# A change to a kernel

A Trainium2 kernel in raw Bass for eight cores. Each change is traced through the code before it is run; then its result is given, and at the end why.

## The inputs

From the reference program:

~~~python
D_MODEL = 1024
BATCH = 8
SEQ = 2048
DEPTH = 1
DEC_BATCH = 32
DEC_SEQ = 32
PAST_LEN = 4096
CHUNK = 64
D_CONV = D_MODEL
D_POOL = D_MODEL
CONV_W = 3
POOL_WINDOWS = (2, 4, 8, 16)
N_POOL_GROUPS = len(POOL_WINDOWS)
POOL_GW = D_POOL // N_POOL_GROUPS
POOL_HIST = max(POOL_WINDOWS) - 1
PLE_DIM = 256
N_IN_COLS = 4 * D_CONV + 2 * D_POOL + 2 * D_MODEL
EPS = 1e-6
kernel_name = "gated_conv_pool_streaming_encoder_step"
def setup_inputs(seed: int = 0) -> dict:
    key = jax.random.key(seed)
    ks = jax.random.split(key, 20)
    f32 = jnp.float32
    nrm = lambda k, shape, scale: jax.random.normal(k, shape, f32) * scale
    return {
        "x_prompt": nrm(ks[0], (BATCH, SEQ, D_MODEL), 1.0),
        "x_sample": nrm(ks[1], (DEC_BATCH, DEC_SEQ, D_MODEL), 1.0),
        "p_prompt": nrm(ks[2], (DEPTH, BATCH, SEQ, PLE_DIM), 1.0),
        "p_sample": nrm(ks[3], (DEPTH, DEC_BATCH, DEC_SEQ, PLE_DIM), 1.0),
        "cache_conv": nrm(ks[4], (DEPTH, DEC_BATCH, CONV_W - 1, D_CONV), 1.0),
        "state_pool": nrm(ks[5], (DEPTH, DEC_BATCH, POOL_HIST, D_POOL), 1.0),
        "g_pre": 1.0 + nrm(ks[6], (DEPTH, D_MODEL), 0.05),
        "w_in": nrm(ks[7], (DEPTH, D_MODEL, N_IN_COLS), D_MODEL ** -0.5),
        "conv_w": nrm(ks[8], (DEPTH, CONV_W, D_CONV), CONV_W ** -0.5),
        "conv_b": nrm(ks[9], (DEPTH, D_CONV), 0.02),
        "w_grp": nrm(ks[10], (DEPTH, N_POOL_GROUPS, POOL_GW, POOL_GW), POOL_GW ** -0.5),
        "pool_scale": 1.0 + nrm(ks[11], (DEPTH, D_POOL), 0.05),
        "w_a_out": nrm(ks[12], (DEPTH, D_CONV, D_MODEL), D_CONV ** -0.5),
        "w_b_out": nrm(ks[13], (DEPTH, D_POOL, D_MODEL), D_POOL ** -0.5),
        "w_o": nrm(ks[14], (DEPTH, D_MODEL, D_MODEL), D_MODEL ** -0.5),
        "g_post": 1.0 + nrm(ks[15], (DEPTH, D_MODEL), 0.05),
        "w_ple": nrm(ks[16], (DEPTH, PLE_DIM, D_MODEL), PLE_DIM ** -0.5),
        "w_pgate": nrm(ks[17], (DEPTH, D_MODEL, D_MODEL), D_MODEL ** -0.5),
    }
~~~

## The kernel

This version passes the check below. Parts that the changes do not touch are left out, as marked.

~~~python
from contextlib import ExitStack
import numpy as np
import concourse.bass as bass
import concourse.mybir as mybir
from concourse.bass_utils import run_bass_kernel_spmd
F32 = mybir.dt.float32
BF16 = mybir.dt.bfloat16
AF = mybir.ActivationFunctionType
ALU = mybir.AluOpType
ENGS = ('pe', 'act', 'dve', 'pool', 'sp')
N_CORES = 8
D = 1024
EPS = 1e-6
WINS = (2, 4, 8, 16)
S_XA, S_BA, S_CA, S_ZA, S_XB, S_ZB, S_GA, S_GB = range(8)
SECS = (S_XA, S_CA, S_BA, S_ZA, S_ZB)
LAT = 0.12
DMA_RATE = 0.30
DMA_LEAD = 1.3
SW_LEAD = 2.3
DMA_START = 2.6
DMA_TAIL = 0.7
MM = 0.2157
def mm_us(n):
    return n / 2400.0 + 0.0025
def act_us(n, ptrs=0):
    return 0.19 + n / 1200.0 + 0.09 * ptrs
def dve_us(n):
    return 0.16 + n / 960.0
def chain_us(n):
    return 0.31 + n / 960.0
def pool_us(n):
    return 0.25 + n * 0.00205
class Region:
    __slots__ = ('name', 'lastw', 'since')
    def __init__(self, name):
        self.name = name
        self.lastw = []
        self.since = []
class Slot:
    __slots__ = ('ap', 'gate', 'owner', 'past', 'name')
    def __init__(self, ap, name, gate=()):
        self.ap = ap
        self.name = name
        self.gate = list(gate)
        self.owner = None
        self.past = []
class Buf:
    __slots__ = ('pools', 'slot', 'left', 'every', 'reg')
    def __init__(self, pools, name):
        self.pools = pools
        self.slot = None
        self.left = 0
        self.every = []
        self.reg = Region(name)
    @property
    def ap(self):
        return self.slot.ap
class Op:
    __slots__ = ('eng', 'emit', 'dur', 'key', 'deps', 'opens', 'bufs', 'dma', 'sem', 'users', 'missing',
                 'ready', 'done', 'at', 'clk', 'know', 'waits', 'tag', 'seq', 'hold', 'out')
class Plan:
    def __init__(self):
        self.all = []
        self.now = 0.0
        self.seqs = {}
        self.filler = None
        self.filler_until = 0.0
    def op(self, eng, emit, dur, key, ins=(), outs=(), opens=(), dma=None, sem=None, after=(), tag='', seq=None, hold=0.0, out=False):
        o = Op()
        o.eng, o.emit, o.dur, o.key, o.dma, o.sem, o.tag = eng, emit, dur, key, dma, sem, tag
        o.opens = list(opens)
        o.users, o.missing, o.ready, o.done, o.at = [], 0, 0.0, None, None
# ... lines 74 to 108 left out
    def schedule(self):
        for o in self.all:
            for y in o.deps:
                y.users.append(o)
            o.missing = len(o.deps)
        ready = {e: [] for e in ENGS}
        free = {'pe': 1.3, 'act': 1.3, 'dve': 1.1, 'pool': 1.0, 'sp': 0.3}
        order = {e: [] for e in ENGS}
        rings = {'sp': [], 'act': [], 'pool': []}
        events = []
        left = len(self.all)
        now = 0.0
        dma_t = 0.0
        def arrive(o):
            ready[o.eng].append(o)
            ready[o.eng].sort(key=lambda z: z.key)
# ... lines 125 to 127 left out
        def finish(o, t):
# ... lines 129 to 135 left out
            for u in o.users:
                u.missing -= 1
                if u.missing == 0:
                    if u.hold:
                        events.append((now + u.hold, len(events), u, None))
                    else:
                        arrive(u)
        turn = {}
        def place(o):
            if o.seq is not None and o.seq[1] != turn.get(o.seq[0], 0):
                return False
            got = []
            for b in o.opens:
                if b.slot is not None:
                    continue
                pick = None
                for pool in b.pools:
                    for s in pool:
                        if s.owner is None and all(g.done is not None for g in s.gate):
                            if pick is None or (s.past[-1].at if s.past else -1.0) < (pick.past[-1].at if pick.past else -1.0):
                                pick = s
                    if pick is not None:
                        break
                if pick is None:
                    for b2, s in got:
                        s.owner = None
                        b2.slot = None
                    return False
                pick.owner = b
                b.slot = pick
                got.append((b, pick))
            for b, s in got:
                o.deps = o.deps + s.past + s.gate
                if o.dma is not None and o.sem is None:
                    o.sem = s.name
            if o.seq is not None:
                turn[o.seq[0]] = o.seq[1] + 1
            return True
        def ring_step(t):
            nonlocal dma_t
            while True:
                heads = [r for r in rings.values() if r and r[0][0] <= dma_t + 1e-9]
                nxt = [r[0][0] for r in rings.values() if r and r[0][0] > dma_t + 1e-9]
                if not heads:
                    if nxt and min(nxt) <= t:
                        dma_t = min(nxt)
                        continue
                    dma_t = t
                    return
                rate = DMA_RATE / len(heads)
                end = min([dma_t + r[0][1] / rate for r in heads] + nxt + [t])
                for r in heads:
                    r[0][1] -= rate * (end - dma_t)
                dma_t = end
                for r in heads:
                    if r[0][1] <= 1e-6:
                        o = r.pop(0)[2]
                        events.append((end + DMA_TAIL, len(events), o, False))
                if end >= t - 1e-12:
                    return
        def ring_next():
            heads = [r for r in rings.values() if r and r[0][0] <= dma_t + 1e-9]
            nxt = [r[0][0] for r in rings.values() if r and r[0][0] > dma_t + 1e-9]
            if heads:
                rate = DMA_RATE / len(heads)
                return min([dma_t + r[0][1] / rate for r in heads] + nxt)
            return min(nxt) if nxt else None
        while left:
            moved = True
            while moved:
                moved = False
                for e in ENGS:
                    if free[e] > now + 1e-9:
                        continue
                    for i, o in enumerate(ready[e][:40]):
                        if place(o):
                            ready[e].pop(i)
                            o.at = now
                            order[e].append(o)
                            free[e] = now + o.dur
                            if o.dma is None:
                                events.append((now + o.dur + LAT, len(events), o, True))
                            else:
                                rings[e].append([max(now + o.dur + (SW_LEAD if e == 'pool' else DMA_LEAD), DMA_START), o.dma, o])
                            left -= 1
                            moved = True
                            break
                    else:
                        if e == 'pe' and self.filler is not None and now < self.filler_until and self.filler_dep.done is not None:
                            o = self.op('pe', self.filler, 0.45 if now < 9.0 else 0.23, 1e6, after=[self.filler_dep], tag='fill')
                            self.all.pop()
                            o.at = now
                            order[e].append(o)
                            free[e] = now + o.dur
                            self.filler_buf.every.append(o)
                            events.append((now + o.dur + LAT, len(events), o, True))
                            moved = True
            times = [f for f in free.values() if f > now + 1e-9] + [ev[0] for ev in events if ev[0] > now + 1e-9]
            rn = ring_next()
            if rn is not None:
                times.append(max(rn, now + 1e-6))
            if not times:
                if left:
                    stuck = [(e, o.tag, o.key) for e in ENGS for o in ready[e][:6]]
                    raise RuntimeError(f"stuck at {now}: {stuck}")
                break
            now = min(times)
            ring_step(now)
            due = sorted([ev for ev in events if ev[0] <= now + 1e-9], key=lambda z: z[0:2])
# ... lines 245 to 253 left out
        every = [o for e in ENGS for o in order[e]]
        pos = {id(o): n for e in ENGS for n, o in enumerate(order[e])}
        every.sort(key=lambda o: (o.at, pos[id(o)]))
        cnt = {}
        known = {e: {} for e in ENGS}
        for o in every:
# ... lines 260 to 268 left out
            for v, y in sorted(ds.values(), key=lambda z: -z[1].at):
# ... lines 270 to 276 left out
                kn[c] = v
            if o.dma is None:
                c, inc = o.eng, 1
            else:
                c, inc = o.sem, 16
            cnt[c] = cnt.get(c, 0) + inc
            o.clk = (c, cnt[c])
            o.know = dict(kn)
        self.cnt = cnt
    def out_sems(self):
        last = {}
        for o in self.order['sp']:
            if o.out:
                last[o.sem] = o.at
        return sorted(last, key=last.get)
    def emit_all(self, nc, stack):
        sems = {c: stack.enter_context(nc.semaphore("s_" + c)) for c in self.cnt}
        block = stack.enter_context(nc.Block())
        names = {'pe': 'tensor', 'act': 'scalar', 'dve': 'vector', 'pool': 'gpsimd', 'sp': 'sync'}
        for eng in ENGS:
            def body(e, eng=eng):
                for o in self.order[eng]:
                    for c, v in o.waits:
                        e.wait_ge(sems[c], v)
                    sem = sems[o.clk[0]]
                    inc = 16 if o.dma is not None else 1
                    o.emit(e, lambda ins, sem=sem, inc=inc: ins.then_inc(sem, inc))
                if eng == 'sp':
                    for c in self.out_sems():
                        e.wait_ge(sems[c], self.cnt[c])
# ... lines 307 to 310 left out
def build_program():
    nc = bass.Bass("TRN2", target_bir_lowering=False)
    def din(name, shape):
        return nc.dram_tensor(name, shape, F32, kind="ExternalInput").ap()
    def dout(name, shape):
        return nc.dram_tensor(name, shape, F32, kind="ExternalOutput").ap()
# ... lines 317 to 332 left out
    wfold = nc.dram_tensor("wfold", [8 * 128, D], BF16, kind="Internal").ap()
    P = Plan()
    OP = P.op
    st = ExitStack()
    with st:
        def sb(name, shape, dt):
            return st.enter_context(nc.sbuf_tensor(name, shape, dt))
        def pool(name, n, shape, dt):
            return [Slot(sb(f"{name}{i}", shape, dt), f"{name}{i}") for i in range(n)]
# ... lines 342 to 368 left out
        def f32slots(t, n, name, gate=()):
            v = t[:].bitcast(F32)
            return [Slot(v[:, i * 1024:(i + 1) * 1024], f"{name}{i}", gate) for i in range(n)]
        banks = [Slot(st.enter_context(nc.psum_tensor(f"ps{b}", [128, 512], F32)), f"ps{b}") for b in range(8)]
# ... lines 373 to 375 left out
        p_wh = []
        p_hq = [Slot(t[:, jj, 0:1024], f"hq{n}{jj}") for n, t in enumerate((vT, qT)) for jj in (6, 7)]
        p_x = f32slots(wo_, 4, "xs") + f32slots(wpg_, 4, "xt")
        p_A = pool("tA", 3, [128, 512], F32)
# ... lines 380 to 389 left out
        R = {}
        def res(name):
            if name not in R:
                R[name] = Region(name)
            return R[name]
        def bank():
            return Buf([banks], "bank")
        idf = Buf([p_s], "idf")
        def f_idf(e, d):
            d(e.memset(idf.ap[:, 0:128], 1.0))
        OP('pool', f_idf, 0.2, -30.9, opens=[idf], tag='idf')
        def f_idf2(e, d):
            d(e.affine_select(out=idf.ap[:, 128:256], in_=idf.ap[:, 0:128], pattern=[[-1, 128]],
                              compare_op=ALU.is_equal, fill=0.0, base=0, channel_multiplier=1))
# ... lines 404 to 408 left out
        def f_c(e, d):
            e.memset(epsc[:], EPS)
            d(e.memset(mhalf[:], -0.5))
# ... lines 412 to 418 left out
        def warm(n):
            def f(e, d):
                ins = None
                for _ in range(n):
                    ins = e.matmul(wb.ap[:, 0:128], lhsT=ident_b[:], rhs=ident_b[:], start=True, stop=True)
                d(ins)
            return f
# ... lines 426 to 428 left out
        for half in range(2):
# ... lines 430 to 432 left out
            for b in range(2 if half == 0 else 3):
# ... lines 434 to 436 left out
                k.N = 128 if k.samp else 512
                k.rel = b * 512
                k.tok = 2048 if k.samp else half * 1024 + b * 512
                k.tiles = []
                for t in range(k.N // 128):
                    tl = Blk()
                    tl.blk = k
                    tl.rel = k.rel + t * 128
                    tl.row = k.tok + t * 128
                    tl.gi = tl.row // 128
                    k.tiles.append(tl)
                info.blocks.append(k)
            info.tiles = [t for k in info.blocks for t in k.tiles]
            halves.append(info)
        H1, H2 = halves
        def hreg(tl):
            return res(f"h_{tl.gi}")
        def areg(name, j, k):
            return res(f"{name}_{j}_{k.half}_{k.b}")
        T0 = 11.0
        PU = 6 * 8 * MM
        SU = 6 * 8 * mm_us(128)
# ... lines 459 to 466 left out
        def norm(tl, key, key_load, pe_tr, load_after=(), hbs=None, hold=0.0, loaded=None):
# ... lines 468 to 472 left out
            else:
                x = Buf([p_x], f"x{gi}")
                o = OP('sp', lambda e, d: d(e.dma_start(out=x.ap, in_=xd[tl.row:tl.row + 128, :])), 0.42, key_load, opens=[x], dma=0.524,
                       after=load_after, tag=f'ldx{gi}', seq='x' if gi < 8 else None)
            tl.load = o
# ... lines 478 to 483 left out
            for h in range(2):
# ... lines 485 to 488 left out
                norm_ops.append(o)
            hv = hT[half]
            if pe_tr:
                tb = bank()
                def f_tr(e, d):
                    ins = None
                    bv = tb.ap[:].bitcast(BF16)
                    for k in range(8):
                        ins = e.transpose(out=bv[:, k * 128:(k + 1) * 128], in_=hb.ap[:, k * 128:(k + 1) * 128], identity=ident_b[:])
                    d(ins)
                o = OP('pe', f_tr, 0.6, key + 0.5, ins=[hb, res("ident")], opens=[tb], tag=f'tr{gi}')
                tl.done_r = hreg(tl)
                OP('dve', lambda e, d: d(e.tensor_copy(out=hv[:, :, tl.rel:tl.rel + 128], in_=tb.ap[:].bitcast(BF16).rearrange("p (k c) -> p k c", k=8))),
                   0.7, key + 0.6, ins=[tb], outs=[hreg(tl)], tag=f'ev{gi}')
                if hbs is not None:
                    early_tr.append(o)
            else:
                o = OP('sp', lambda e, d: d(e.dma_start_transpose(out=hv[:, :, tl.rel:tl.rel + 128], in_=hb.ap[:])), 1.7, key + 0.5,
                       ins=[hb], outs=[hreg(tl)], dma=0.45, sem=f"htr{gi % 4}", tag=f'dtr{gi}')
                if hbs is not None:
                    early_tr.append(o)
        def blkw(t, b):
            return t[b * 128:(b + 1) * 128, :].rearrange("p (k c) -> p k c", k=8)
        def load_w(src, key, pools, name, after=(), rd=(), mb=0.524):
            w = Buf(pools, name)
            w_op = OP('pool', lambda e, d: d(e.dma_start(out=w.ap[:], in_=src)), 0.56, key, ins=list(rd), opens=[w], dma=mb, after=after, tag=name, seq='w')
            return w, w_op
        pe_hist = []
        def group(key, bk, N, parts, w, act, ins, opens, tag):
            def f(e, d):
                ins_ = None
                for kk in range(8):
                    ins_ = e.matmul(bk.ap[:, parts[0]:parts[1]], lhsT=w.ap[:, kk, :], rhs=act(kk), start=(kk == 0), stop=(kk == 7))
                d(ins_)
            o = OP('pe', f, 8 * mm_us(N), key, ins=ins, outs=([] if opens else [bk]), opens=([bk] if opens else []), tag=tag)
            pe_hist.append(o)
            return o
        def kview(ap, k):
            if k.samp:
                return ap[:, 0:128].rearrange("p (s c) -> p s c", s=4)
            return ap[:, 0:k.N]
        def tview(t, j, k):
            if k.samp:
                return t[:, j, k.rel:k.rel + 128].rearrange("p (s c) -> p s c", s=4)
            return t[:, j, k.rel:k.rel + k.N]
        def win(ap, k, off, lo, hi):
            if k.samp:
                return ap[:, 0:4 * (off + 32)].rearrange("p (s c) -> p s c", s=4)[:, :, lo:hi]
            return ap[:, lo:hi]
        def p1_groups(j, k, ws, key, tilewise, gs):
            N = k.N
            hv = hT[k.half]
            bks = [bank() for _ in gs]
            gops = []
            if tilewise:
                for n, tl in enumerate(k.tiles):
                    for i, g in enumerate(gs):
                        c0 = n * 128
                        go = group(key + 1.73 * max(i, n) + 0.1 * n + 0.01 * i, bks[i], 128, (c0, c0 + 128), ws[g],
                                   lambda kk, tl=tl: hv[:, kk, tl.rel:tl.rel + 128], [ws[g], hreg(tl)], n == 0, f'p1t_{j}_{k.b}_{g}_{n}')
                        gops.append(go)
            else:
                for i, g in enumerate(gs):
                    gops.append(group(key + 8 * mm_us(N) * i, bks[i], N, (0, N), ws[g], lambda kk: hv[:, kk, k.rel:k.rel + N],
                                      [ws[g]] + [hreg(t) for t in k.tiles], True, f'p1_{k.half}_{j}_{k.b}_{g}'))
            return bks, gops
        def p1_conv(j, k, ws, key, tilewise):
            N = k.N
            Es = 32 if k.samp else N
            (b_xa, b_ca, b_ba, b_za), gops = p1_groups(j, k, ws, key, tilewise, (0, 1, 2, 3))
            cw = lambda t: sml[:, j, t:t + 1]
            sm = res("sml")
            g8 = 8 * mm_us(N)
            ke = key + g8
            U = Buf([p_U], "U")
            tu = res(f"tu{j}")
            if k.samp:
                OP('dve', lambda e, d: d(e.tensor_copy(out=win(U.ap, k, 2, 0, 2), in_=hist[:, j, 0:8].rearrange("p (s c) -> p s c", s=4))),
                   0.16, ke, ins=[res("hist")], opens=[U], after=[gops[0]], tag='uin')
            else:
                OP('dve', lambda e, d: d(e.tensor_copy(out=U.ap[:, 0:2], in_=tails[:, j, 0:2])), 0.16, ke, ins=[tu], opens=[U], after=[gops[0]], tag='uin')
            xa = Buf([p_A], "xa")
            OP('act', lambda e, d: d(e.copy(out=kview(xa.ap, k), in_=kview(b_xa.ap, k))), act_us(N), ke + 0.01, ins=[b_xa], opens=[xa], tag='xa')
            OP('dve', lambda e, d: d(e.tensor_tensor(out=win(U.ap, k, 2, 2, 2 + Es), in0=kview(b_ca.ap, k), in1=kview(xa.ap, k), op=ALU.mult)),
               chain_us(N), ke + g8, ins=[b_ca, xa], outs=[U], tag='u')
            if k.samp:
                OP('dve', lambda e, d: d(e.tensor_copy(out=tails[:, j, 2:10].rearrange("p (s c) -> p s c", s=4), in_=win(U.ap, k, 2, 32, 34))),
                   0.2, ke + 6 * g8, ins=[U, res("tsu")], outs=[res(f"tsu{j}")], tag='uout')
            else:
                OP('dve', lambda e, d: d(e.tensor_copy(out=tails[:, j, 0:2], in_=U.ap[:, N:N + 2])), 0.16, ke + g8 + 0.01, ins=[U], outs=[tu], tag='uout')
            c = Buf([p_B], "c")
            cv = lambda: kview(c.ap, k)
            OP('act', lambda e, d: d(e.activation(out=cv(), in_=win(U.ap, k, 2, 2, 2 + Es), func=AF.Identity, bias=cw(3), scale=cw(2))),
               act_us(N, 2), ke + g8 + 0.02, ins=[U, sm], opens=[c], tag='c0')
            OP('dve', lambda e, d: d(e.scalar_tensor_tensor(out=cv(), in0=win(U.ap, k, 2, 1, 1 + Es), scalar=cw(1), in1=cv(), op0=ALU.mult, op1=ALU.add)),
               chain_us(N), ke + g8 + 0.03, ins=[U, sm, c], outs=[c], tag='c1')
            OP('dve', lambda e, d: d(e.scalar_tensor_tensor(out=cv(), in0=win(U.ap, k, 2, 0, Es), scalar=cw(0), in1=cv(), op0=ALU.mult, op1=ALU.add)),
               chain_us(N), ke + g8 + 0.04, ins=[U, sm, c], outs=[c], tag='c2')
            OP('dve', lambda e, d: d(e.tensor_tensor(out=cv(), in0=kview(b_ba.ap, k), in1=cv(), op=ALU.mult)),
               chain_us(N), ke + 2 * g8 + 0.05, ins=[b_ba, c], outs=[c], tag='c3')
            sz = Buf([p_sz], "sz")
            OP('act', lambda e, d: d(e.activation(out=kview(sz.ap, k), in_=kview(b_za.ap, k), func=AF.Silu)), act_us(N), ke + 3 * g8,
# ... lines 591 to 593 left out
        def p1_pool(j, k, ws, key):
            N = k.N
            Es = 32 if k.samp else N
            jp = j // 2
            W = WINS[jp]
            (b_xb, b_zb), gops = p1_groups(j, k, ws, key, False, (5, 4))
            g8 = 8 * mm_us(N)
            ke = key + g8
            X = Buf([p_X], "X")
# ... lines 603 to 608 left out
            E = 16 + Es
# ... lines 610 to 616 left out
            while w < W:
                nlo = lo + w
                nxt = Buf([p_s], "s")
                def f(e, d, cur=cur, nxt=nxt, nlo=nlo, w=w):
                    d(e.tensor_tensor(out=win(nxt.ap, k, 16, nlo, E), in0=win(cur.ap, k, 16, nlo, E), in1=win(cur.ap, k, 16, nlo - w, E - w), op=ALU.add))
                OP('pool', f, pool_us(N + 16), ke + 0.1 * w, ins=[cur], opens=[nxt], tag='ps')
                cur, lo, w = nxt, nlo, w * 2
            sw = cur
            first = k.half == 0 and k.b == 0
            if first:
                fx = Buf([p_sg], "fx")
                OP('dve', lambda e, d: d(e.tensor_tensor(out=fx.ap[:, 0:16], in0=sw.ap[:, 16:32], in1=invcnt[:, jp, :], op=ALU.mult)), 0.2,
                   ke + 1.79, ins=[sw, res("invcnt")], opens=[fx], tag='fx')
            OP('dve', lambda e, d: d(e.scalar_tensor_tensor(out=win(sw.ap, k, 16, 16, E), in0=win(sw.ap, k, 16, 16, E), scalar=1.0 / W,
                                                             in1=win(X.ap, k, 16, 16, E), op0=ALU.mult, op1=ALU.subtract)),
               dve_us(N), ke + 1.8, ins=[sw, X], outs=[sw], tag='q')
            if first:
                OP('dve', lambda e, d: d(e.tensor_tensor(out=sw.ap[:, 16:32], in0=fx.ap[:, 0:16], in1=X.ap[:, 16:32], op=ALU.subtract)), 0.2,
                   ke + 1.82, ins=[fx, X, sw], outs=[sw], tag='fx2')
            OP('dve', lambda e, d: d(e.scalar_tensor_tensor(out=tview(qT, j, k), in0=win(sw.ap, k, 16, 16, E), scalar=sml[:, j, 4:5], in1=kview(zb.ap, k),
                                                             op0=ALU.mult, op1=ALU.mult)),
               dve_us(N), ke + 1.9, ins=[sw, zb, res("sml")], outs=[areg("q", j, k)], after=early_tr if j >= 6 and k.half == 0 else (), tag='q2')
        def fold(jp, wt, key, pools):
            ws = []
            for c in range(2):
                w = Buf(pools, f"wf{jp}{c}")
                for hh in range(2):
                    bk = bank()
                    def f(e, d, bk=bk, c=c, hh=hh):
                        ins = None
                        for i in range(4):
                            kk = 4 * hh + i
                            for cb in range(2):
                                ins = e.matmul(bk.ap[:, i * 128:(i + 1) * 128], lhsT=wt[cb].ap[:, kk, :], rhs=wgrp[:, jp, cb, c * 128:(c + 1) * 128],
                                               start=(cb == 0), stop=(cb == 1))
                        d(ins)
                    OP('pe', f, 8 * mm_us(128), key + 0.45 * (2 * c + hh), ins=list(wt) + [res(f"wgrp{jp}")], opens=[bk], tag=f'fold{jp}')
                    OP('act' if hh else 'dve', (lambda e, d, bk=bk, hh=hh, w=w: d(e.copy(out=w.ap[:, 4 * hh:4 * hh + 4, :], in_=bk.ap[:].rearrange("p (k c) -> p k c", k=4)))) if hh else
                       (lambda e, d, bk=bk, hh=hh, w=w: d(e.tensor_copy(out=w.ap[:, 4 * hh:4 * hh + 4, :], in_=bk.ap[:].rearrange("p (k c) -> p k c", k=4)))),
                       act_us(512) if hh else dve_us(512), key + 0.45 * (2 * c + hh) + 0.5, ins=[bk], opens=([w] if hh == 0 else []), outs=([w] if hh else []), tag='foldev')
                j = 2 * jp + c
                OP('sp', lambda e, d, w=w, j=j: d(e.dma_start(out=wfold[j * 128:(j + 1) * 128, :].rearrange("p (k c) -> p k c", k=8), in_=w.ap[:])), 0.42, key + 4.0,
                   ins=[w], outs=[res(f"wfold{j}")], dma=0.26, sem=f"stwf{j % 2}", tag=f'stwf{j}')
                ws.append(w)
            return ws
        def hist_fold(key):
            bk = bank()
            OP('dve', lambda e, d: d(e.tensor_copy(out=hist16[:], in_=hist[:, :, 8:68])), 0.7, key - 1.0, ins=[res("hist")], outs=[res("hist16")], tag='hist16')
            def f(e, d):
                ins = None
                for j in range(8):
                    jp, c = j // 2, j % 2
                    for cb in range(2):
                        ins = e.matmul(bk.ap[:, j * 60:(j + 1) * 60], lhsT=wgrp[:, jp, cb, c * 128:(c + 1) * 128], rhs=hist16[:, 2 * jp + cb, :],
                                       start=(cb == 0), stop=(cb == 1))
                d(ins)
            OP('pe', f, 1.0, key, ins=[res("hist16")] + [res(f"wgrp{g}") for g in range(4)], opens=[bk], tag='histf')
            OP('dve', lambda e, d: d(e.tensor_copy(out=hist[:, :, 8:68], in_=bk.ap[:, 0:480].rearrange("p (j c) -> p j c", j=8))), 0.7, key + 1.0,
               ins=[bk, res("hist16")], outs=[res("histf")], tag='histev')
        def raw_xb(j, w, key):
            bk = bank()
            def f(e, d):
                ins = None
                for kk in range(8):
                    ins = e.matmul(bk.ap[:, 0:75].rearrange("p (s c) -> p s c", s=5), lhsT=w.ap[:, kk, :],
                                   rhs=hT[1][:, kk, 992:1152].rearrange("p (s c) -> p s c", s=5)[:, :, 17:32], start=(kk == 0), stop=(kk == 7))
                d(ins)
            OP('pe', f, 0.42, key, ins=[w] + [hreg(t) for t in H2.tiles[7:]], opens=[bk], tag=f'raw{j}')
            OP('dve', lambda e, d: d(e.tensor_copy(out=tails[:, j, 10:85], in_=bk.ap[:, 0:75])), 0.25, key + 2.0, ins=[bk, res("tsx")], outs=[res(f"tsx{j}")], tag='rawev')
        p2_last = [None]
        def p2_unit(j, k, ws, key, gate_m):
            N = k.N
            hv = hT[k.half]
            g8 = sum(8 * mm_us(kb.N) for kb in halves[k.half].blocks)
            key = key + sum(8 * mm_us(kb.N) for kb in halves[k.half].blocks[:k.b])
            bks = [bank() for _ in range(4)]
            srcs = [(lambda kk: hv[:, kk, k.rel:k.rel + N], [hreg(t) for t in k.tiles])] * 2 + [
                (lambda kk: vT[:, kk, k.rel:k.rel + N], [areg("v", jj, k) for jj in range(8)]),
                (lambda kk: qT[:, kk, k.rel:k.rel + N], [areg("q", jj, k) for jj in range(8)])]
            for g, (act, rr) in enumerate(srcs):
                o = group(key + g8 * g, bks[g], N, (0, N), ws[g], act, [ws[g]] + rr, True, f'p2_{k.half}_{j}_{k.b}_{g}')
                (k.p2h if g < 2 else k.p2v).append(o)
            ke = key + 8 * mm_us(N)
            tt = []
            for g in range(2):
                t = Buf([p_A if g == 0 else p_B], "t")
                tt.append(t)
                OP('act', lambda e, d, t=t, g=g: d(e.activation(out=t.ap[:, 0:N], in_=bks[g].ap[:, 0:N], func=AF.Tanh, scale=0.5)), act_us(N), ke + g8 * g,
                   ins=[bks[g]], opens=[t], tag='tanh')
            for g in range(2):
                OP('dve', lambda e, d, g=g: d(e.scalar_tensor_tensor(out=tt[g].ap[:, 0:N], in0=tt[g].ap[:, 0:N], scalar=1.0, in1=bks[2 + g].ap[:, 0:N],
                                                                    op0=ALU.add, op1=ALU.mult)),
                   chain_us(N), ke + g8 * (2 + g), ins=[tt[g], bks[2 + g]], outs=[tt[g]], tag='gate')
            OP('pool', lambda e, d: d(e.tensor_tensor(out=mT[:, j, k.rel:k.rel + N], in0=tt[0].ap[:, 0:N], in1=tt[1].ap[:, 0:N], op=ALU.add)),
               pool_us(N), ke + g8 * 3 + 0.8, ins=tt, outs=[areg("m", j, k)], after=gate_m, tag='m')
        def p3_tile(tl, key, bigx, big, step, pe_tr, last):
# ... lines 713 to 715 left out
            OP('pool', lambda e, d: d(e.dma_start(out=pT.ap[:], in_=pd[gi * 128:(gi + 1) * 128, :].rearrange("p (k c) -> p k c", k=2))), 0.56, key - 8.0,
               opens=[pT], dma=0.13, tag=f'ldp{gi}')
            x = Buf(bigx, "xr")
            OP('sp', lambda e, d: d(e.dma_start(out=x.ap, in_=xd[tl.row:tl.row + 128, :])), 0.42, key - 8.0, opens=[x], dma=0.524, tag=f'ldxr{gi}')
            ob = [bank(), bank()]
            hb = Buf([p_hb], "x1b")
            ow = Buf(big, "ow")
            for h in range(2):
                def f(e, d, h=h):
                    ins = None
                    for kk in range(8):
                        ins = e.matmul(ob[h].ap[:], lhsT=mT[:, kk, tl.rel:tl.rel + 128], rhs=wo[:, kk, h * 512:(h + 1) * 512], start=(kk == 0), stop=(kk == 7))
                    d(ins)
                OP('pe', f, 8 * MM, key + 0.1 * h, ins=[res(f"wo{n}") for n in range(8)] + [areg("m", jj, k) for jj in range(8)], opens=[ob[h]], tag=f'o{gi}')
# ... lines 730 to 750 left out
            if pe_tr:
                tb = bank()
                def f_tr(e, d):
                    ins = None
                    bv = tb.ap[:].bitcast(BF16)
                    for kk in range(8):
                        ins = e.transpose(out=bv[:, kk * 128:(kk + 1) * 128], in_=hb.ap[:, kk * 128:(kk + 1) * 128], identity=ident_b[:])
                    d(ins)
                OP('pe', f_tr, 0.6, key - 4.0, ins=[hb, res("ident")], opens=[tb], tag='x1tr')
                OP('dve', lambda e, d: d(e.tensor_copy(out=x1T.ap[:], in_=tb.ap[:].bitcast(BF16).rearrange("p (k c) -> p k c", k=8))), 0.7, key - 4.0,
                   ins=[tb], opens=[x1T], tag='x1ev')
            else:
                OP('sp', lambda e, d: d(e.dma_start_transpose(out=x1T.ap[:], in_=hb.ap[:])), 1.7, key + 5.0, ins=[hb], opens=[x1T], dma=0.45, tag=f'dtx{gi}')
            pieces = ((0, 256), (256, 512), (512, 768), (768, 896), (896, 1024)) if last else ((0, 512), (512, 1024))
            for h, (c0, c1) in enumerate(pieces):
                sl = slice(c0, c1)
                n = c1 - c0
                bg, be = bank(), bank()
                def f_g(e, d, bg=bg, sl=sl, n=n):
                    ins = None
                    for kk in range(8):
                        ins = e.matmul(bg.ap[:, 0:n], lhsT=x1T.ap[:, kk, :], rhs=wpg[:, kk, sl], start=(kk == 0), stop=(kk == 7))
                    d(ins)
                def f_e(e, d, be=be, sl=sl, n=n):
                    ins = None
                    for kk in range(2):
                        ins = e.matmul(be.ap[:, 0:n], lhsT=pT.ap[:, kk, :], rhs=wple[:, kk, sl], start=(kk == 0), stop=(kk == 1))
                    d(ins)
                og = []
# ... lines 780 to 791 left out
                OP(eng, lambda e, d, sl=sl, sg=sg, n=n: d(e.tensor_tensor(out=ow.ap[:, sl], in0=sg.ap[:, 0:n], in1=ow.ap[:, sl], op=ALU.add)),
                   (dve_us(n) if eng == 'dve' else pool_us(n)), ke + 0.8, ins=[sg, ow, owh[c0 // 512]], outs=[yr], tag='y')
                if last:
                    OP('sp', lambda e, d, sl=sl: d(e.dma_start(out=yd[tl.row:tl.row + 128, sl], in_=ow.ap[:, sl])), 0.42, ke + 1.0,
                       ins=[ow, yr], dma=0.00052 * n, sem=f"st{h}_{gi}", out=True, tag=f'sty{gi}')
            if not last:
                OP('sp', lambda e, d: d(e.dma_start(out=yd[tl.row:tl.row + 128, :], in_=ow.ap)), 0.42, key + step + 5.0, ins=[ow, owh[0], owh[1]], dma=0.524,
                   sem=f"st_{gi % 4}", out=True, tag=f'sty{gi}')
        x0 = Buf([p_x], "x0")
        x0_load = OP('sp', lambda e, d: d(e.dma_start(out=x0.ap, in_=xd[0:128, :])), 0.42, -39.5, opens=[x0], dma=0.524, tag='ldx0', seq='x')
        OP('sp', lambda e, d: d(e.dma_start(out=grow[0:1, :], in_=g_pre[0:1, :])), 0.4, -39.0, outs=[r_vreg], dma=0.02, sem="ld_g", tag='ldg', seq='x')
        gb = [bank(), bank()]
        for h in range(2):
            OP('pe', lambda e, d, h=h: d(e.matmul(gb[h].ap[:], lhsT=ones[:], rhs=grow[:, h * 512:(h + 1) * 512], start=True, stop=True)),
               1.7, -30.0 + h, ins=[res("ones"), r_vreg], opens=[gb[h]], tag='gbc_mm')
            OP('dve', lambda e, d, h=h: d(e.tensor_copy(out=gbc[:, h * 512:(h + 1) * 512], in_=gb[h].ap[:])), dve_us(512), -29.0 + h,
               ins=[gb[h]], outs=[res(f"gbc{h}")], tag='gbc_cp')
        for n, tl in enumerate(H1.tiles[:4]):
            norm(tl, -20.0 + n, -38.0 + n + (1.0 if n else -1.5), True, loaded=(x0, x0_load) if n == 0 else None)
        def f_t0(e, d):
            e.memset(ptail[:], 0.0)
            d(e.memset(tails[:], 0.0))
        OP('pool', f_t0, 0.85, -18.0, after=[H1.tiles[1].pow], outs=[res(f"tu{j}") for j in range(8)] + [res(f"tx{j}") for j in range(8)] + [res("tsu"), res("tsx")], tag='tails0')
        def f_inv(e, d):
            ins = None
            for g, W in enumerate(WINS):
                ins = e.memset(invcnt[:, g, W - 1:16], 1.0 / W)
                for t in range(W - 1):
                    ins = e.memset(invcnt[:, g, t:t + 1], 1.0 / (t + 1))
            d(ins)
        OP('pool', f_inv, 1.1, 8.0, after=[H1.tiles[2].pow], outs=[res("invcnt")], tag='invcnt')
        OP('sp', lambda e, d: d(e.dma_start(out=sml[:], in_=sm5.rearrange("p (j c) -> p j c", j=8))), 0.4, -33.0, outs=[res("sml")], dma=0.3, sem="ld_sml", tag='ldsml', seq='x')
        OP('dve', lambda e, d: d(e.tensor_copy(out=stats[:, 16, 1:2], in_=wb.ap[:, 0:1])), 0.2, -10.5, ins=[wb, H1.tiles[3].done_r], outs=[res("warm_out")], tag='warm_out')
        wins = {}
        w_ops = {}
        def load_secs(half, j, key, pools, secs, after=()):
            ws = wins.setdefault((half, 1, j), [None] * 6)
            for g in secs:
                ws[g], w_ops[(half, j, g)] = load_w(blkw(w_in, SECS[g] * 8 + j), key + 1.5 * g, pools, f'w{half}{j}{g}', after)
        def load_wt(jp, key, pools):
            wt = []
            for cb in range(2):
                w, o = load_w(w_xbt[(2 * jp + cb) * 128:(2 * jp + cb + 1) * 128, :].rearrange("p (k c) -> p k c", k=8), key + 0.1 * cb, pools, f't{jp}{cb}')
                wt.append(w)
            o = OP('pool', lambda e, d: d(e.dma_start(out=wgrp[:, jp, :, :], in_=w_grp[jp * 256:(jp + 1) * 256, :].rearrange("(k p) c -> p k c", k=2))), 0.6,
                   key + 0.3, outs=[res(f"wgrp{jp}")], dma=0.26, sem=f"ld_wgrp{jp}", tag='ldwgrp', seq='w')
            return wt
        def load_p2(half, j, key, pools):
            ws = []
            for g, src in enumerate((blkw(w_in, S_GA * 8 + j), blkw(w_in, S_GB * 8 + j), blkw(w_a_out, j), blkw(w_b_out, j))):
                w, o = load_w(src, key + 1.5 * g, pools, f'v{half}{j}{g}')
                ws.append(w)
            wins[(half, 2, j)] = ws
            return o
        FU = 4 * 8 * mm_us(128)
        G8 = 8 * MM
        def h2_norms(j, kj):
            for n in {2: (), 3: (0, 1), 4: (2, 3), 5: (4, 5), 6: (6, 7), 7: (8,)}[j]:
                norm(H2.tiles[n], kj + 5.0 + 8.0 * (n % 2), kj - 10.0 + 8.0 * (n % 2), False, load_after=[w_ops[(0, j, 4)]], hold=4.0)
        load_secs(0, 0, -32.0, [p_w, p_wm], (0, 1, 2, 3))
        load_secs(0, 1, -22.0, [p_w, p_wm], (0, 1, 2, 3), [H1.tiles[0].pow])
        for n, tl in enumerate(H1.tiles[4:]):
            norm(tl, -10.0 + n, -32.0 + n, True, hbs=[p_hq])
        wt = load_wt(0, -14.0, [p_w, p_wm])
# ... lines 856 to 867 left out
        for jp in range(1, 4):
# ... lines 869 to 875 left out
            for j in (2 * jp, 2 * jp + 1):
                kj = kp + FU + (j % 2) * 2 * PU
                wins[(0, 1, j)][5] = wf[j % 2]
                if j == 4:
                    OP('sp', lambda e, d: d(e.dma_start(out=hist[:], in_=smh.rearrange("p (j c) -> p j c", j=8))), 0.4, 60.0, outs=[res("hist")], dma=0.3,
                       sem="ld_hist", tag='ldhist', after=[w_ops[(0, 3, 4)]])
                for k in H1.blocks:
                    p1_conv(j, k, wins[(0, 1, j)], kj + k.b * PU, False)
# ... lines 884 to 892 left out
        for name, dst, src, nk in (("wo", wo, w_o, 8), ("wpg", wpg, w_pgate, 8)):
            for kk in range(nk):
                rl.append((name, dst, src, kk))
        p2_done = []
        for j in range(8):
            kj = T_P2[0] + j * 2 * 4 * 8 * MM
            w_last = load_p2(0, j, kj - 30.0, [p_w])
            for name, dst, src, kk in rl[2 * j:2 * j + 2]:
                OP('pool', lambda e, d, dst=dst, src=src, kk=kk: d(e.dma_start(out=dst[:, kk, :], in_=src[kk * 128:(kk + 1) * 128, :])), 0.57, kj - 5.0,
                   outs=[res(f"{name}{kk}")], dma=0.524, sem=f"ld_{name}{kk}", after=norm_done + (p2_done[-1:] if j > 1 else []), tag=f'{name}{kk}')
            if j == 1:
                OP('pool', lambda e, d: d(e.dma_start(out=wple[:], in_=w_ple.rearrange("(k p) c -> p k c", k=2))), 0.8, kj, outs=[res("wple")], dma=1.05, sem="ld_wple", after=[w_last], tag='ldwple')
                OP('dve', lambda e, d: d(e.tensor_scalar(out=wple[:], in0=wple[:], scalar1=0.5, scalar2=None, op0=ALU.mult)), 0.7, kj + 10.0,
                   ins=[res("wple")], outs=[res("wple")], tag='wple2')
            if j == 2:
                OP('sp', lambda e, d: d(e.dma_start(out=gbc[:], in_=g_post[0:1, :].partition_broadcast(128))), 0.42, kj, outs=[res("gbc0"), res("gbc1"), res("gpost")], dma=0.5,
                   sem="ld_gpost", after=norm_done, tag='ldgpost')
                OP('dve', lambda e, d: d(e.tensor_scalar(out=gbc[:], in0=gbc[:], scalar1=0.5, scalar2=None, op0=ALU.mult)), 0.7, kj + 10.0,
                   ins=[res("gpost")], outs=[res("gpost")], tag='gpost2')
# ... lines 912 to 919 left out
        for j in range(8):
            kj = T_P1[1] + j * per_j
            load_secs(1, j, kj - 25.0, [p_wh, p_w], (0, 1, 2, 3, 4))
            w, o = load_w(wfold[j * 128:(j + 1) * 128, :].rearrange("p (k c) -> p k c", k=8), kj - 20.0, [p_wh, p_w], f'wx{j}', rd=[res(f"wfold{j}")], mb=0.26)
            wins[(1, 1, j)][5] = w
            w_raw, o = load_w(blkw(w_in, S_XB * 8 + j), kj - 19.0, [p_wh, p_w], f'wr{j}')
            tl = H1.tiles[j]
            p3_tile(tl, kj + 4.0, [p_big[:1]], [p_big[1:]], 12.0, False, False)
            for k in H2.blocks:
# ... lines 929 to 931 left out
        for j in range(8):
# ... lines 933 to 936 left out
            if j == 1:
                OP('sp', lambda e, d: d(e.dma_start(out=std, in_=tails[:].rearrange("p j c -> p (j c)"))), 0.42, kj + 5.0,
                   ins=[res(f"tu{n}") for n in range(8)] + [res(f"tsu{n}") for n in range(8)] + [res(f"tsx{n}") for n in range(8)],
                   dma=0.35, sem="st_tails", out=True, tag='sttails')
        gateV = [o for k in H2.blocks for o in k.p2v]
        p_big2 = f32slots(vT_, 4, "bv", gate=gateV) + f32slots(qT_, 4, "bq", gate=gateV)
        for n, tl in enumerate(H2.tiles):
# ... lines 944 to 947 left out
_NC_CACHE = {}
# ... lines 949 to 982 left out
~~~

## The check

Each version is built for the chip and then run in the instruction-level simulator with its race detector on. The run must end, and the outputs must be finite and agree with the reference within bounds. A version can fail by a data race, a semaphore race, a deadlock, NaN or inf, wrong values, a read of memory that it has not written, or a refusal by the build. The simulator fills memory that was never written with NaN and refuses most reads of bytes that still belong to an earlier tile.

## Change 1, to the kernel above

~~~diff
--- before.py
+++ after.py
@@ -15,12 +15,14 @@
 S_XA, S_BA, S_CA, S_ZA, S_XB, S_ZB, S_GA, S_GB = range(8)
 SECS = (S_XA, S_CA, S_BA, S_ZA, S_ZB)
 LAT = 0.12
-DMA_RATE = 0.30
+DMA_RATE = ((0.0, 0.36), (4.4, 0.20), (7.0, 0.33), (46.0, 0.30))
 DMA_LEAD = 1.3
 SW_LEAD = 2.3
 DMA_START = 2.6
 DMA_TAIL = 0.7
 MM = 0.2157
+def dma_rate(t):
+    return [r for t0, r in DMA_RATE if t0 <= t + 1e-9][-1]
 def mm_us(n):
     return n / 2400.0 + 0.0025
 def act_us(n, ptrs=0):
@@ -182,8 +184,8 @@
                         continue
                     dma_t = t
                     return
-                rate = DMA_RATE / len(heads)
-                end = min([dma_t + r[0][1] / rate for r in heads] + nxt + [t])
+                rate = dma_rate(dma_t) / len(heads)
+                end = min([dma_t + r[0][1] / rate for r in heads] + nxt + [t] + [t0 for t0, _ in DMA_RATE if t0 > dma_t + 1e-9])
                 for r in heads:
                     r[0][1] -= rate * (end - dma_t)
                 dma_t = end
@@ -197,8 +199,8 @@
             heads = [r for r in rings.values() if r and r[0][0] <= dma_t + 1e-9]
             nxt = [r[0][0] for r in rings.values() if r and r[0][0] > dma_t + 1e-9]
             if heads:
-                rate = DMA_RATE / len(heads)
-                return min([dma_t + r[0][1] / rate for r in heads] + nxt)
+                rate = dma_rate(dma_t) / len(heads)
+                return min([dma_t + r[0][1] / rate for r in heads] + nxt + [t0 for t0, _ in DMA_RATE if t0 > dma_t + 1e-9])
             return min(nxt) if nxt else None
         while left:
             moved = True
@@ -541,11 +543,13 @@
             bks = [bank() for _ in gs]
             gops = []
             if tilewise:
-                for n, tl in enumerate(k.tiles):
+                starts = (0, 1, 2) if k.b else (0, 1, 2, 3)
+                for n in starts:
+                    end = min([c for c in starts if c > n] + [4])
                     for i, g in enumerate(gs):
-                        c0 = n * 128
-                        go = group(key + 1.73 * max(i, n) + 0.1 * n + 0.01 * i, bks[i], 128, (c0, c0 + 128), ws[g],
-                                   lambda kk, tl=tl: hv[:, kk, tl.rel:tl.rel + 128], [ws[g], hreg(tl)], n == 0, f'p1t_{j}_{k.b}_{g}_{n}')
+                        c0, c1 = n * 128, end * 128
+                        go = group(key + 1.73 * max(i, n) + 0.1 * n + 0.01 * i, bks[i], c1 - c0, (c0, c1), ws[g],
+                                   lambda kk, c0=c0, c1=c1: hv[:, kk, k.rel + c0:k.rel + c1], [ws[g]] + [hreg(t) for t in k.tiles[n:end]], n == 0, f'p1t_{j}_{k.b}_{g}_{n}')
                         gops.append(go)
             else:
                 for i, g in enumerate(gs):
@@ -656,7 +660,7 @@
                        act_us(512) if hh else dve_us(512), key + 0.45 * (2 * c + hh) + 0.5, ins=[bk], opens=([w] if hh == 0 else []), outs=([w] if hh else []), tag='foldev')
                 j = 2 * jp + c
                 OP('sp', lambda e, d, w=w, j=j: d(e.dma_start(out=wfold[j * 128:(j + 1) * 128, :].rearrange("p (k c) -> p k c", k=8), in_=w.ap[:])), 0.42, key + 4.0,
-                   ins=[w], outs=[res(f"wfold{j}")], dma=0.26, sem=f"stwf{j % 2}", tag=f'stwf{j}')
+                   ins=[w], outs=[res(f"wfold{j}")], dma=0.26, sem=f"stwf{j}", tag=f'stwf{j}')
                 ws.append(w)
             return ws
         def hist_fold(key):
~~~

### Trace

1. The diff, hunk by hunk.
- Hunk 1: `DMA_RATE` becomes a table of (start time, rate), and `dma_rate(t)` is added. Only the planner's clock is touched.
- Hunk 2: `ring_step` uses `dma_rate(dma_t)` and adds the table's breakpoints to the candidates for `end`.
- Hunk 3: `ring_next` gets the same two changes.
- Hunk 4: the tilewise branch of `p1_groups` merges tiles 2 and 3 into one group when `k.b` is nonzero. It touches the banks `bks[i]`, columns `c0:c1`, `hT` columns and the `hreg` regions.
- Hunk 5: the `wfold` stores use `stwf{j}` (8 semaphores) in place of `stwf{j % 2}` (2 semaphores).

2. Hunk 1. Can `[...][-1]` index an empty list? The first entry starts at 0.0 and `dma_t` starts at 0.0, so the list is never empty. At t = 2.6 the rate is 0.36, at 4.4 it is 0.20, at 7.0 it is 0.33 and from 46.0 it is 0.30. All rates are positive, so no division by zero occurs.

3. Hunks 2 and 3. Can the planner stall at a breakpoint? With `dma_t` = 4.0 and a head active, `ring_next` returns at most 4.4, `now` becomes 4.4, and `ring_step` sets `dma_t = end` and returns on `end >= t - 1e-12`. On the next call the filter `t0 > dma_t + 1e-9` drops 4.4 and offers 7.0. After 46.0 the list is empty, and `[t]` or the head terms keep `min` defined. Time advances at every breakpoint.

4. What the new rates change: placement order per engine, slot picks, and the number of `fill` matmuls. Are slot reuses ordered by semaphores or only by the model's time? `place` takes a slot only when `s.owner is None` and then adds `o.deps = o.deps + s.past + s.gate`. Waits are derived from the dependencies over all ops sorted by `o.at`, and `emit_all` emits `e.wait_ge(sems[c], v)` for each. An op arrives only after its dependencies finish in model time, so every wait points to an op placed earlier and the printed logic forms no wait cycle. The bodies of `op`, `finish` and the wait loop are left out.

5. Can the planner raise "stuck" under the new order? Weight loads are kept in order by `seq='w'`, and the first x loads by `seq='x'`. The rates move by at most a third, between 4.4 and 7.0, and by 10 to 20 percent elsewhere before 46. Pool sizes are partly left out, so this stays a small open possibility.

6. Shared DMA semaphores under the new timing. The Trainium skill, "DMA: Bandwidth & Descriptors", warns that two DMAs in flight on one semaphore let a wait pass on the later one's increments. The shared names are checked in turn.
- Slot-named semaphores (`o.sem = s.name`): the next DMA into a slot depends on `s.past`, so the earlier load was consumed first.
- `htr{gi % 4}`: H2 tiles are gi 8 to 16, issued in pairs per j. gi 8 and 12 are two j apart and each carries `load_after=[w_ops[(0, j, 4)]]`. No printed line orders dtr12 after dtr8 directly. Whether lines 260 to 276 add one is not visible. The distance is about 4·PU, roughly 41 µs of matmul time, against a 0.45 transfer, and the diff does not alter it.
- `st_{gi % 4}`: H1 tiles four apart are four phase-one rounds apart, all after t = 46, where the rate is the old 0.30.

7. Hunk 5. Before, stwf0 and stwf2 shared a semaphore. Now each j from 0 to 7 gets one increment of 16, and the reader `load_w(wfold[...], rd=[res(f"wfold{j}")])` waits for 16 on `stwf{j}`. Only that one store can meet the wait. Six semaphores are added. `sems` is built from `self.cnt`: four engines (every SP op is a DMA), the DMA slots, 16 for `ld_wo`/`ld_wpg`, and the `htr`, `st` and `ld` names. The slot counts are left out, so the total cannot be formed. The overview in the Trainium skill, "Trainium Architecture — The Big Picture", gives 256 per core, and the named ones come to about 50.

8. Hunk 4, `k.b == 0`. `starts` = (0,1,2,3), and `end` gives 1, 2, 3, 4. Columns are 0:128, 128:256, 256:384 and 384:512. The rhs is `k.rel + c0`, which equals `tl.rel = k.rel + t*128`. Inputs are `k.tiles[n:n+1]`. This is identical to the old code.

9. Hunk 4, `k.b == 1`, with `k.rel` = 512 in H1.
- n=0: end 1, bank columns 0:128, hT 512:640, tile gi 4.
- n=1: end 2, bank columns 128:256, hT 640:768, gi 5.
- n=2: `min([] + [4])` = 4, bank columns 256:512, hT 768:1024, `k.tiles[2:4]` = gi 6 and 7.

All 512 columns are covered once. Output and rhs are both 256 wide, inside one bank. Both `hreg` regions are in `ins`, so the merged group waits for ev6 and ev7. `c0` and `c1` are bound as lambda defaults, and `hv` and `k` are fixed per call.

10. The sample block has one tile and N = 128, so `starts` would overrun it if it were tilewise. The printed calls pass `False`. The other calls are left out. The key term `1.73 * max(i, n)` and the constant 4 fit the start-up blocks of H1, which has no sample block (`range(2 if half == 0 else 3)`).

11. Written-bits. Each group is eight consecutive matmuls in one op, with `start=(kk == 0)`. The Trainium skill, "PSUM — Partial Sum Buffer", states that a first matmul clears bits over the bank but not data, and that matmuls complete in program order. Group n=2 clears the bits after groups 0 and 1 have finished, so their sums stay. It then overwrites and accumulates its own 256 columns. No two groups in a bank are open at once.

12. Opening and reading. n == 0 still opens the bank, and later groups list it in `outs`. The readers `xa`, `u`, `c3` and the Silu list the bank in `ins` and are created after the groups, so they follow the last writer, now n=2. `gops[0]` is still n=0, i=0, and `uin` keeps the same anchor. `gops` and `pe_hist` shrink by four entries for this block. Any use by index lies in omitted lines.

13. Is there a new cycle through `p_hq`? Tiles 4 to 7 use slots in vT and qT rows 6 and 7, and `q2` is gated by `early_tr` for j ≥ 6. The merged group adds only a dependency of tile 6's columns on ev7, which needs a free bank. This block holds four of the eight banks, and `tr7` has key about −6.5, ahead of the phase-one groups. If both tilewise blocks held all eight, block 0's readers depend only on tiles 0 to 3 and would release banks.

14. Weighing. No printed line yields a certain fault. The open points are a reordering that exposes an undeclared dependency or shared semaphore, and a planner stall, both only possible. The riskiest new access is the 256-column rhs `hv[:, kk, 768:1024]`, closed by `[hreg(t) for t in k.tiles[n:end]]`. The version is expected to pass.

Verdict before the run: it passes the check (chance of passing: 82 in 100).

### Result

The version passed the check.

## Why change 1 passed

A near version failed with a semaphore race:

~~~text
SemaphoreRace: SP (I-8617) increments semaphore 132:s_stwf1 from 16 to 32 and is not ordered after Pool (I-7777)'s wait for it >= 16, which can be met by SP (I-8609) (incremented it to 16) and also by this update: on hardware the wait may pass after either.
~~~

From that version to this one:

~~~diff
--- before.py
+++ after.py
@@ -661,5 +661,5 @@
                 j = 2 * jp + c
                 OP('sp', lambda e, d, w=w, j=j: d(e.dma_start(out=wfold[j * 128:(j + 1) * 128, :].rearrange("p (k c) -> p k c", k=8), in_=w.ap[:])), 0.42, key + 4.0,
-                   ins=[w], outs=[res(f"wfold{j}")], dma=0.26, sem=f"stwf{j % 2}", tag=f'stwf{j}')
+                   ins=[w], outs=[res(f"wfold{j}")], dma=0.26, sem=f"stwf{j}", tag=f'stwf{j}')
                 ws.append(w)
             return ws
~~~

The change moves the planner's DMA clock, so the emitted order of ops can shift while the declared dependencies of the `wfold` stores and their reloads stay as they were. The weakest spot under a shifted order is a DMA semaphore shared by several transfers.

With `sem=f"stwf{j % 2}"`, the stores j = 1, 3, 5, 7 all increment `s_stwf1`, by 16 each. The reload `load_w(wfold[...], rd=[res(f"wfold{j}")])` runs on the Pool queue in the second half, and for j = 1 it needs 16. The message names a Pool wait for >= 16 that SP (I-8609), to 16, or SP (I-8617), from 16 to 32, can meet. The pair is likely `stwf1` and `stwf3`. The message does not say which Pool op waits: it may be `wx1`, or a Pool load that takes over the slot the store read, which depends on the store through `s.past`. No printed line orders the second store after that wait or after the first store's increment.

The rule comes from the message and agrees with the Trainium skill, "DMA: Bandwidth & Descriptors", which warns that two DMAs in flight on one semaphore can let a wait pass on the later one's increments: a wait for one transfer's 16 needs a private semaphore, or the second increment ordered after that wait or after the first increment. With `sem=f"stwf{j}"` each of the 8 semaphores gets one increment of 16, and one store alone can meet each wait.

The earlier passing kernel had `j % 2` too. What protected it is not printed; its order may have made this wait redundant in the partly omitted wait loop, or put the second store after it or after the first store's increment, and the new rates or the merged groups may have removed that. Behaviour on the chip: not run.

The trace in hindsight. Step 7 decided it: one increment of 16 per `stwf{j}`, so a single store meets each wait. It did not see that this hunk was required under the new timing. Step 14 ranked the 256-column rhs as riskiest, while the near run shows the shared `wfold` semaphore was the live danger.

Step 4's slot argument did not cover shared semaphores. Step 6 closed `htr` and `st_` by distance in time rather than by an ordering line. Steps 4, 5, 6, 7, 10 and 12 rested on left-out lines. The pass settles the planner stall, the semaphore count, the tilewise sample block and any indexed use of `gops`.

To carry over. When a change alters the timing constants of a planner that derives its waits from the emitted order, list every DMA semaphore shared by several transfers. For each wait on one, check that only the intended transfer's 16 can meet it, by a private semaphore or an explicit ordering.
